# A change to a kernel

A Trainium2 kernel in raw Bass for eight cores. Each change is traced through the code before it is run; then its result is given, and at the end why.

## The inputs

From the reference program:

~~~python
D_MODEL = 1024
BATCH = 1
SEQ = 2048
DEPTH = 1
MEM_LEN = 256
EXPAND = 2
D_MIX = EXPAND * D_MODEL
D_CONV = 3 * D_MIX // 8
D_GMLP = 3 * D_MIX // 8
D_XATT = D_MIX - D_CONV - D_GMLP
N_XHEADS = 4
XHEAD_DIM = D_XATT // N_XHEADS
CONV_WIDTH = 31
N_CONV_GROUPS = D_CONV // 128
CHUNK = 128
GMLP_HEAD = 128
N_GMLP_HEADS = D_GMLP // GMLP_HEAD
ALPHA = (2.0 * DEPTH) ** 0.25
BETA = (8.0 * DEPTH) ** -0.25
LN_EPS = 1e-5
D_IN_PROJ = 3 * D_CONV + 3 * D_GMLP + 2 * D_XATT
kernel_name = "hybrid_conv_gmlp_memxattn_deepnorm"
_drawn_inputs = setup_inputs
def setup_inputs(seed: int = 0) -> dict:
    key = jax.random.key(seed)
    ks = jax.random.split(key, 20)
    f32 = jnp.float32
    L = DEPTH
    nrm = lambda k, shp: jax.random.normal(k, shp, f32)
    return {
        "x": nrm(ks[0], (BATCH, SEQ, D_MODEL)),
        "mem": nrm(ks[1], (BATCH, MEM_LEN, D_MODEL)),
        "w_in": nrm(ks[2], (L, D_MODEL, D_IN_PROJ)) * D_MODEL ** -0.5,
        "b_in": 0.02 * nrm(ks[3], (L, D_IN_PROJ)),
        "conv_w": nrm(ks[4], (L, CONV_WIDTH, D_CONV)) * CONV_WIDTH ** -0.5,
        "conv_b": 0.02 * nrm(ks[5], (L, D_CONV)),
        "conv_ln_g": 1.0 + 0.05 * nrm(ks[6], (L, D_CONV)),
        "conv_ln_b": 0.02 * nrm(ks[7], (L, D_CONV)),
        "gmlp_ln_g": 1.0 + 0.05 * nrm(ks[8], (L, D_GMLP)),
        "gmlp_ln_b": 0.02 * nrm(ks[9], (L, D_GMLP)),
        "gmlp_ws": nrm(ks[10], (L, N_GMLP_HEADS, CHUNK, CHUNK)) * CHUNK ** -0.5,
        "gmlp_bs": 1.0 + 0.05 * nrm(ks[11], (L, N_GMLP_HEADS, CHUNK)),
        "w_kv": nrm(ks[12], (L, D_MODEL, 2 * D_XATT)) * D_MODEL ** -0.5,
        "b_kv": 0.02 * nrm(ks[13], (L, 2 * D_XATT)),
        "w_out": nrm(ks[14], (L, D_MIX, D_MODEL)) * (D_MIX ** -0.5) * BETA,
        "b_out": 0.02 * nrm(ks[15], (L, D_MODEL)),
        "ln_g": 1.0 + 0.05 * nrm(ks[16], (L, D_MODEL)),
        "ln_b": 0.02 * nrm(ks[17], (L, D_MODEL)),
    }
def setup_inputs(seed=0):
    import zlib
    import numpy as np
    out = dict(_drawn_inputs(seed))
    spreads = {}
    factors = {'mem': 3.901,
     'b_in': 8.0,
     'conv_b': 8.0,
     'conv_ln_g': 22.166,
     'conv_ln_b': 59.451,
     'gmlp_ln_g': 37.279,
     'gmlp_ln_b': 198.394,
     'gmlp_bs': 25.392,
     'w_kv': 3.712,
     'b_kv': 49.342,
     'b_out': 18.961,
     'ln_b': 2.881}
    for name, (base, spread) in spreads.items():
        noise = np.random.default_rng([zlib.crc32(name.encode()), seed]).standard_normal(out[name].shape)
        drawn = base * np.exp(spread * noise) if base else spread * noise
        out[name] = __import__('jax').numpy.asarray(drawn.astype(out[name].dtype))
    for name, factor in factors.items():
        out[name] = (out[name] * factor).astype(out[name].dtype)
    return out
~~~

## The kernel

This version passes the check below. Parts that the changes do not touch are left out, as marked.

~~~python
from contextlib import ExitStack
import numpy as np
import concourse.bass as bass
from concourse import mybir
P = 128
CORES = 8
HALO = 32
F32 = mybir.dt.float32
F32R = mybir.dt.float32r
ACT = mybir.ActivationFunctionType
ALU = mybir.AluOpType
AX = mybir.AxisListType
def panel_order(n_out):
    order = []
    for p in range(3):
        order += [("glu", p), ("a", p)]
    order += [("k", 0), ("k", 1), ("q", 0), ("q", 1), ("x_gate", 0), ("x_gate", 1), ("mem_v", 0), ("mem_v", 1)]
    for kind in ("v", "u", "gmlp_gate", "conv_gate"):
        order += [(kind, p) for p in range(3)]
    return order + [("out", n) for n in range(n_out)]
FIRST = {"a": 0, "glu": 6, "conv_gate": 12, "u": 18, "v": 24, "gmlp_gate": 30, "q": 36, "x_gate": 40}
FIRST_KV = {"k": 0, "mem_v": 4}
Y_FIRST = [12, 14, 6, 8, 10, 0, 2, 4]
def layer(nc, x, x_rows, mem, weights, columns, ws, bias_rows, out_rows, out):
    KD, XW = x.shape[1:]
    OWN, D = x_rows.shape
    MEM = mem.shape[2]
    NH = ws.shape[1]
    DC = NH * P
    NG = DC // P
    DX = bias_rows.shape[1] - 2 * DC
    NX = DX // P
    T = OWN // P
    MC = MEM // P
    HALF = 512
    LAST, _, PW = weights.shape
    PC = PW // KD
    N_OUT = (2 * DC + DX) // PC
    IN = LAST - N_OUT
    NC_IN = (6 * DC + 2 * DX) // P
    KV = 2 * NX
    NV = NC_IN + KV + 5 * NG
    TAPS = (columns.shape[1] - NV - 1) // NG
    ALPHA = 2.0 ** 0.25
    EPS = 1e-5
    SCALE = float(P) ** -0.5
    C2 = DC // 2
    KH = KD // 2
    assert NG == 6 and NH == 6 and NX == 4 and KD == 8 and T == 2 and MC == 2 and D == 2 * HALF
    assert TAPS - 1 <= HALO and XW == HALO + OWN and OWN == PC and MEM == PC and PW == 2 * D
    panels = panel_order(N_OUT)
    assert len(panels) == LAST
    first, y_first = FIRST, Y_FIRST
    GATES = 3
    WARM = 18
    LATE = 3
    side = {9: [("row_sum", 0)], 10: [("score", 0)], 11: [("score", 1)], 14: [("p_turn", 0)], 15: [("p_turn", 1)],
            16: [("attend", 0)], 17: [("attend", 1)], 21: [("mix", 0)], 22: [("mix", 1)], 23: [("mix", 2)],
            IN: [("c_turn", 0), ("c_turn", 1)], IN + 1: [("c_spread", 0)]}
    PAIR_USES = [s for j in sorted(side) for s in side[j]]
    use_of = {k: u for u, k in enumerate(PAIR_USES)}
    tap_ops = iter([(g, k) for g in range(NG) for k in range(TAPS + 1)])
    TAP_COUNTS = [9, 9, 9, 9, 9, 10, 10, 10, 9, 8, 9, 13, 12, 10, 9, 9, 11, 9, 8, 4, 4, 2]
    assert sum(TAP_COUNTS) == NG * (TAPS + 1)
    tap_plan = {2 + i: [next(tap_ops) for _ in range(n)] for i, n in enumerate(TAP_COUNTS)}
    WR = 3
    PIECES = {0: (1, 1, 2, 2, 1, 1), 1: (2, 2, 2, 2), 2: (4, 4)}
    XQ = len(PIECES[0])
    pieces_of = lambda j: len(PIECES[j]) if j in PIECES else 1
    pieces_to = lambda j: sum(pieces_of(i) for i in range(j + 1))
    k_piece = lambda j, n: slice(sum(PIECES[j][:n]), sum(PIECES[j][:n + 1]))
    def piece(j, n, part="all"):
        k = k_piece(j, n) if j in PIECES else slice(0, KD)
        at, width = k.start * PC, (k.stop - k.start) * PC
        cut = at + (3 * width // 8 if j < 5 or j == LAST - 1 else 7 * width // 8 if j < IN else 6 * width // 8)
        return {"all": slice(at, at + width), "gpsimd": slice(at, cut), "vector": slice(cut, at + width)}[part]
    OUT_PARTS = [(t, slice(half * HALF, (half + 1) * HALF)) for t in range(T) for half in range(2)]
    APART = OUT_PARTS[1]
    QUARTER = HALF // 2
    LAST_QUARTERS = [slice(HALF + q * QUARTER, HALF + (q + 1) * QUARTER) for q in range(2)]
    ctx = ExitStack()
    with ctx:
        def sb(name, shape, dt=F32, where=ctx):
            return where.enter_context(nc.sbuf_tensor(name, shape, dt))
        def sem(name):
            return ctx.enter_context(nc.semaphore(name))
        PS = ctx.enter_context(nc.psum_tensor("banks", [P, 8, HALF], F32))
# ... lines 88 to 101 left out
        ident = sb("ident", [P, P])
# ... lines 103 to 108 left out
        N_LN = 3 * T
        bn = sb("bn", [P, N_LN, 4, 6])
        mv = sb("mean_var", [P, N_LN, 2])
        ve = sb("var_eps", [P, N_LN])
        rstd = sb("rstd", [P, N_LN])
# ... lines 114 to 121 left out
        ws_low = sb("ws_lower", [P, NH, P], F32, early)
        early.close()
        yp = sb("y_split", [P, N_OUT, 2, 2 * OWN], F32R)
        early = ExitStack()
        kt = sb("k_split", [P, 2, NX, MEM], F32R, early)
        early.close()
        mixed = sb("mix_scaled", [P, 2, 2, T, P])
        gated = sb("gate_tmp", [P, GATES, 2, OWN])
        early = ExitStack()
        x_hi = sb("x_hi", [P, KD, XW], F32R, early)
        x_lo = sb("x_lo", [P, KD, XW], F32R, early)
        early.close()
        out_bc = sb("out_rows", [P, 3, D])
# ... lines 135 to 142 left out
        vec_col = lambda k, c: cols[:, NC_IN + KV + k * NG + c:NC_IN + KV + k * NG + c + 1]
        CONV_B, CONV_G, CONV_BETA, GMLP_G, GMLP_BETA = range(5)
# ... lines 145 to 148 left out
        PAIR = 2 * 2 * MC * OWN
        p_part = lambda part, p: qpv[:, p * PAIR + part * PAIR // 2:p * PAIR + (part + 1) * PAIR // 2].rearrange(
            "p (h c s) -> p h c s", h=2, c=MC)
        q_part = lambda part, hd: qpv[:, PAIR + (hd * 2 + part) * OWN:PAIR + (hd * 2 + part + 1) * OWN]
        v_part = lambda part, t: qpv[:, (part * T + t) * DC:(part * T + t + 1) * DC]
        y_part = lambda part, n: yp[:, n, part, :].rearrange("p (c s) -> p c s", c=2)
        y_pair = lambda n: y[:, y_first[n]:y_first[n] + 2, :]
        c_norm = h[:, :, 0:OWN]
        def pair_of(kind, i):
            p = use_of[(kind, i)] % 2
            return PS[:, 2 * p:2 * p + 2, :]
        def bank_of(j, c=0):
            if j < 6:
                return PS[:, 4 + (2 * j + c) % 3, 0:XW]
            return PS[:, 4 + (j - 6) % 3, :].rearrange("p (c s) -> p c s", c=2)
        out_bank = lambda t, half: PS[:, ((6, 4), (5, 7))[t][half], :]
        quarter_bank = lambda q: out_bank(0, q)[:, 0:QUARTER]
        acc = [PS[:, 7, k * OWN:(k + 1) * OWN] for k in range(2)]
        mix_sums = lambda p: pair_of("mix", p).rearrange("p a (t n s) -> p a t n s", t=T, n=2)
        x_landed = [sem(f"x{n}_landed") for n in range(XQ)]
        mem_landed, rows_landed = sem("memory_landed"), sem("residual_landed")
        w_landed = [sem(f"w_landed{s}") for s in range(WR)]
        piece_landed = {(j, n): sem(f"panel{j}_piece{n}_landed") for j in PIECES for n in range(pieces_of(j))}
        cols_landed, ws_landed = sem("columns_landed"), sem("ws_landed")
        bias_landed, out_rows_landed = sem("bias_rows_landed"), sem("out_rows_landed")
        stored = sem("out_stored")
# ... lines 175 to 187 left out
        vm_added, vm_hi, vm_split = sem("memory_v_biased"), sem("memory_v_hi"), sem("memory_v_split")
        v_added, v_ready = sem("v_biased"), sem("v_ready")
        ln_stats, ln_mean, ln_var, ln_rstd = sem("ln_stats"), sem("ln_mean_var"), sem("ln_var_eps"), sem("ln_rstd")
        v_normed, vn_hi = sem("v_normed"), sem("v_norm_hi")
        vn_split = [sem("v_norm_split_by_gpsimd"), sem("v_norm_split_by_vector")]
        u_ready, gg_ready, gate_ready = sem("u_ready"), sem("gmlp_gate_ready"), sem("conv_gate_ready")
        mix_done, mix_scaled, mix_gated = sem("mixed"), sem("mix_scaled"), sem("mix_times_u")
        scored, max_ready, nmax_ready = sem("scored"), sem("score_max_ready"), sem("neg_max_ready")
        exp_done, inv_ready = sem("exp_done"), sem("inv_sums_ready")
        p_ready = sem("probs_ready")
        p_turned, p_hi, p_split = sem("probs_turned"), sem("probs_hi"), sem("probs_split")
        pv_done, attended = sem("pv_done"), sem("attended")
        c_turned, c_widened, c_spread = sem("conv_turned"), sem("conv_moments_wide"), sem("conv_moments_spread")
        c_centred, c_normed, c_act = sem("conv_centred"), sem("conv_normed"), sem("conv_activated")
        gate_used = sem("gate_tmp_used")
        y_hi_ready, y_split = sem("y_hi_ready"), sem("y_split_ready")
# ... lines 204 to 206 left out
        LN_V, LN_C, LN_O = 0, T, 2 * T
        STATS_V, STATS_C = 3 * T, 3 * T + 2 * T
        def landed(j, n):
            if j in PIECES:
                return piece_landed[j, n], 16
            return w_landed[j % WR], 16 * sum(i not in PIECES for i in range(j % WR, j + 1, WR))
        def bank_released(j):
            kind, p = panels[j]
            return {"glu": (sig_ready, 2 * (p + 1)), "a": (h_raw, 2 * (p + 1)), "k": (k_split, 2 * (p + 1)),
                    "q": (q_split, 2 * (p + 1)), "x_gate": (x_gate_ready, 2 * (p + 1)), "mem_v": (vm_added, p + 1),
                    "v": (v_added, p + 1), "u": (u_ready, 2 * (p + 1)), "gmlp_gate": (gg_ready, 2 * (p + 1)),
                    "conv_gate": (gate_ready, 2 * (p + 1))}[kind]
        def chunk_released(n):
            kind, p = panels[n // 2]
            return (sig_ready if kind == "glu" else h_raw), 2 * p + n % 2 + 1
        def pair_released(u):
            kind, i = PAIR_USES[u]
            return {"row_sum": (bias_ready, NH), "score": (exp_done, i + 1), "p_turn": (p_split, i + 1),
                    "attend": (attended, i + 1), "mix": (mix_scaled, 4 * (i + 1)),
                    "c_turn": (ln_stats, STATS_V + 2 * (i + 1)), "c_spread": (c_normed, 1)}[kind]
        def y_final(n):
            return (attended, n + 1) if n < 2 else (gate_used, n - 1)
        block = ctx.enter_context(nc.Block())
        @block.sync
        def _(sp):
            def load_piece(j, n):
                e = piece(j, n)
                sp.dma_start(wstage[:, j % WR, e], weights[j][:, e]).then_inc(landed(j, n)[0], 16)
            def load_w(j):
                if j >= WR:
                    sp.wait_ge(w_lo_pool, pieces_to(j - WR))
                    sp.wait_ge(w_lo_dve, pieces_to(j - WR))
                for n in range(pieces_of(j)):
                    load_piece(j, n)
# ... lines 241 to 263 left out
            for n, (t, e) in enumerate(OUT_PARTS):
                if (t, e) == APART:
                    sp.wait_ge(apart_done, 1)
                else:
                    sp.wait_ge(ln_done, sum(part != APART for part in OUT_PARTS[:n + 1]))
                sp.dma_start(out[t * P:(t + 1) * P, e], rows[:, t, e]).then_inc(stored, 16)
            sp.wait_ge(stored, len(OUT_PARTS) * 16)
        @block.tensor
        def _(pe):
            def product(dst, terms):
                for n, (w, v) in enumerate(terms):
                    m = pe.matmul(dst, w, v, start=(n == 0), stop=(n == len(terms) - 1))
                return m
            def three(w, v, steps):
                return [(w(a, k), v(b, k)) for k in range(steps) for a, b in ((0, 0), (0, 1), (1, 0))]
# ... lines 279 to 329 left out
            def side_stage(kind, i):
# ... lines 331 to 366 left out
                elif kind == "mix":
                    for split in vn_split:
                        pe.wait_ge(split, 1)
                    for c in range(2):
                        hd = 2 * i + c
                        for t in range(T):
                            m = product(mix_sums(i)[:, c, t, :, :],
                                        [(v_part(a, t)[:, hd * P:(hd + 1) * P], wst[:, :, hd, :]) for a in range(2)])
                    m.then_inc(mix_done, 1)
                elif kind == "c_turn":
                    pe.wait_ge(conv_summed, NG)
                    for c in range(NG):
                        m = pe.transpose(dst[:, c // 3, c % 3 * P:(c % 3 + 1) * P],
                                         c_norm[:, c, i * P:(i + 1) * P], ident[:])
                    m.then_inc(c_turned, 1)
                elif kind == "c_spread":
                    pe.wait_ge(c_widened, 2)
                    for n in range(2):
                        for t in range(T):
                            m = pe.transpose(dst[:, 0, (n * T + t) * P:(n * T + t + 1) * P], mixed[:, 0, n, t, :], ident[:])
                    m.then_inc(c_spread, 1)
            def project_out(n, t, e, d, first_n=0, last_n=N_OUT - 1):
                s = (IN + n) % WR
                panel = whl[:, s, :, :].rearrange("p h (c n) -> p h c n", c=2)
                for c in range(2):
                    yh, yl = (y_part(a, n)[:, c, t * P:(t + 1) * P] for a in range(2))
                    wh, wl = (panel[:, b, c, e] for b in range(2))
                    pe.matmul(d, yh, wh, start=(n == first_n and c == 0), stop=False)
                    pe.matmul(d, yh, wl, start=False, stop=False)
                    m = pe.matmul(d, yl, wh, start=False, stop=(n == last_n and c == 1))
                return m
            def project_half(n, t, half):
                last_n = N_OUT - LATE - 1 if (t, half) == (T - 1, 1) else N_OUT - 1
                return project_out(n, t, slice(half * HALF, (half + 1) * HALF), out_bank(t, half), last_n=last_n)
            def out_operands(n):
                pe.wait_ge(w_lo_pool, pieces_to(IN + n))
                pe.wait_ge(w_lo_dve, pieces_to(IN + n))
                pe.wait_ge(y_split, n + 1)
            pe.wait_ge(const_ready, 1)
            for n in range(WARM):
# ... lines 407 to 437 left out
        def _(act):
            def hi_piece(j, n):
                e = piece(j, n)
                act.wait_ge(*landed(j, n))
                act.copy(whl[:, j % WR, 0, e], wstage[:, j % WR, e]).then_inc(w_hi, 1)
            def weight_hi(j):
                if j >= WR:
                    act.wait_ge(panel_done, j - WR + 1)
                for n in range(pieces_of(j)):
                    hi_piece(j, n)
            def evacuate(j):
# ... lines 449 to 456 left out
                for c in range(2):
# ... lines 458 to 467 left out
                    if kind == "k":
                        act.activation(kt[:, 0, 2 * p + c, :], src, ACT.Identity, bias=bias).then_inc(k_hi, 1)
                    elif kind == "q":
                        act.activation(q_part(0, 2 * p + c), src, ACT.Identity, bias=bias).then_inc(q_hi, 1)
                    elif kind == "x_gate":
                        act.activation(y[:, 12 + 2 * p + c, :], src, ACT.Silu, bias=bias).then_inc(x_gate_ready, 1)
                    elif kind == "u":
                        act.activation(y[:, 6 + 2 * p + c, :], src, ACT.Gelu_apprx_tanh, bias=bias).then_inc(u_ready, 1)
                    elif kind == "gmlp_gate":
                        act.activation(gated[:, p, c, :], src, ACT.Silu, bias=bias).then_inc(gg_ready, 1)
                    else:
                        act.activation(y[:, 2 * p + c, :], src, ACT.Silu, bias=bias).then_inc(gate_ready, 1)
            def x_hi_piece(n):
                k = k_piece(0, n)
                act.wait_ge(x_landed[n], 16)
                act.copy(x_hi[:, k, :], x_stage[:, k, :]).then_inc(x_hi_ready, 1)
            def exponentials(i):
                act.wait_ge(nmax_ready, i + 1)
                for c in range(2):
                    for t in range(T):
                        hd = 2 * i + c
                        m = act.activation(probs[:, i, c * T + t, :], pair_of("score", i)[:, c, t * MEM:(t + 1) * MEM],
                                           ACT.Exp, bias=nmx[:, hd, t:t + 1], scale=SCALE, accum_out=sums[:, hd, t:t + 1])
                m.then_inc(exp_done, 1)
            def normalise_probs(i):
                act.wait_ge(inv_ready, i + 1)
                for n in range(2 * T):
                    hd, t = 2 * i + n // T, n % T
                    m = act.activation(probs[:, i, n, :], probs[:, i, n, :], ACT.Identity, scale=inv[:, hd, t:t + 1])
                m.then_inc(p_ready, 1)
            def memory_v_hi(p):
                act.wait_ge(vm_added, p + 1)
                act.copy(vm[:, 0, :, p * PC:(p + 1) * PC], vm_full(p)).then_inc(vm_hi, 1)
            def probs_hi(i):
                act.wait_ge(p_turned, i + 1)
                act.copy(p_part(0, i), pair_of("p_turn", i).rearrange("p h (c s) -> p h c s", c=MC)).then_inc(p_hi, 1)
            def v_norm_hi(t):
                act.wait_ge(v_normed, t + 1)
                act.wait_ge(pv_done, 2)
                act.copy(v_part(0, t), v_act[:, t, :]).then_inc(vn_hi, 1)
            def y_hi(n):
                act.wait_ge(*y_final(n))
                act.copy(y_part(0, n), y_pair(n)).then_inc(y_hi_ready, 1)
            def conv_silu(p):
                act.wait_ge(c_normed, 1)
                act.wait_ge(gate_used, p + 1)
                for c in range(2):
                    g = 2 * p + c
                    act.activation(gated[:, p, c, :], c_norm[:, g, :], ACT.Silu, bias=vec_col(CONV_BETA, g),
                                   scale=vec_col(CONV_G, g)).then_inc(c_act, 1)
            act.wait_ge(const_ready, 1)
            act.activation(primed[:], ones[:, 0:1].bitcast(F32), ACT.Sigmoid)
            for n in range(XQ):
                x_hi_piece(n)
                hi_piece(0, n)
# ... lines 523 to 527 left out
            for j in range(IN):
# ... lines 529 to 537 left out
                if j == 2:
                    act.wait_ge(mem_landed, 16)
                    for k in (slice(0, KH), slice(KH, KD)):
                        act.copy(mem_parts[:, 0, k, :], mem_stage[:, k, :]).then_inc(mem_hi, 1)
                elif j == 6:
                    act.wait_ge(msk, 1)
                    act.copy(wst[:, 0, :, :], ws_low[:]).then_inc(ws_hi, 1)
                elif j == 11:
                    exponentials(0)
# ... lines 547 to 553 left out
                    y_hi(0)
                elif j == 18:
                    y_hi(1)
                elif j == 19:
                    for t in range(T):
                        v_norm_hi(t)
                elif j in (24, 25):
                    y_hi(j - 22)
            y_hi(4)
            weight_hi(IN + WR)
            weight_hi(IN + WR + 1)
            conv_silu(0)
            conv_silu(1)
            y_hi(5)
# ... lines 568 to 576 left out
            act.activation(rows[:, t, e], rows[:, t, e], ACT.Identity,
                           scale=rstd[:, LN_O + t:LN_O + t + 1]).then_inc(apart_scaled, 1)
        @block.gpsimd
        def _(pool):
            def weight_lo(j):
                for n in range(pieces_of(j)):
                    e = piece(j, n, "gpsimd")
                    pool.wait_ge(w_hi, pieces_to(j - 1) + n + 1)
                    pool.tensor_tensor(whl[:, j % WR, 1, e], wstage[:, j % WR, e], whl[:, j % WR, 0, e].bitcast(F32),
                                       ALU.subtract).then_inc(w_lo_pool, 1)
            def inv_std(count, n, width):
                pool.wait_ge(ln_var, count)
                pool.tensor_tensor(rstd[:, n:n + width], ve[:, n:n + width], neg_half[:, 0:width], ALU.pow).then_inc(ln_rstd, 1)
            pool.memset(ident[:], 0.0).then_inc(idr, 1)
            pool.memset(neg_half[:], -0.5)
            pool.wait_ge(idr, 1)
            pool.affine_select(out=ident[:], in_=ident[:], compare_op=ALU.not_equal, fill=1.0, base=0,
                               pattern=[[-1, P]], channel_multiplier=1).then_inc(idr, 1)
            for j in range(WR):
                weight_lo(j)
            for j in range(IN):
                if j == 3:
                    pool.wait_ge(mem_hi, 1)
                    pool.tensor_tensor(mem_parts[:, 1, 0:KH, :], mem_stage[:, 0:KH, :], mem_parts[:, 0, 0:KH, :].bitcast(F32),
                                       ALU.subtract).then_inc(mem_split[0], 1)
                weight_lo(j + WR)
                if j == 5:
                    pool.wait_ge(ws_landed, 16)
                    pool.affine_select(out=ws_low[:], in_=ws_nat[:], compare_op=ALU.is_ge, fill=0.0, base=0,
                                       pattern=[[0, NH], [1, P]], channel_multiplier=-1).then_inc(msk, 1)
                elif j == 7:
                    pool.wait_ge(ws_hi, 1)
                    pool.tensor_tensor(wst[:, 1, :, :], ws_low[:], wst[:, 0, :, :].bitcast(F32), ALU.subtract).then_inc(ws_split, 1)
                elif j in (12, 13):
                    p = j - 12
                    pool.wait_ge(vm_hi, p + 1)
                    e = slice(p * PC, (p + 1) * PC)
                    pool.tensor_tensor(vm[:, 1, :, e], vm_full(p), vm[:, 0, :, e].bitcast(F32),
                                       ALU.subtract).then_inc(vm_split, 1)
                elif j == 18:
                    inv_std(1, LN_V, T)
                elif j == 19:
                    pool.wait_ge(vn_hi, 1)
                    pool.tensor_tensor(v_part(1, 0), v_act[:, 0, :], v_part(0, 0).bitcast(F32),
                                       ALU.subtract).then_inc(vn_split[0], 1)
                elif 21 <= j < 24:
                    p = j - 21
                    pool.wait_ge(mix_scaled, 4 * (p + 1))
                    pool.wait_ge(u_ready, 2 * (p + 1))
                    u = y[:, 6 + 2 * p:8 + 2 * p, :]
                    pool.tensor_tensor(u, mixed[:, p % 2].rearrange("p c t s -> p c (t s)"), u, ALU.mult).then_inc(mix_gated, 1)
                elif j == 25:
                    inv_std(2, LN_C, T)
            for j in range(IN + WR, LAST):
                weight_lo(j)
            for t in range(T):
                inv_std(3 + t, LN_O + t, 1)
                if t == APART[0]:
                    e = APART[1]
                    pool.wait_ge(apart_scaled, 1)
                    pool.tensor_tensor(rows[:, t, e], rows[:, t, e], lnb_bc[:, e], ALU.add).then_inc(apart_done, 1)
        @block.vector
        def _(dve):
            def lo_piece(j, n):
                e = piece(j, n, "vector")
                dve.wait_ge(w_hi, pieces_to(j - 1) + n + 1)
                dve.tensor_tensor(whl[:, j % WR, 1, e], wstage[:, j % WR, e], whl[:, j % WR, 0, e].bitcast(F32),
                                  ALU.subtract).then_inc(w_lo_dve, 1)
            def weight_lo(j):
                for n in range(pieces_of(j)):
                    lo_piece(j, n)
            def x_lo_piece(n):
                k = k_piece(0, n)
                dve.wait_ge(x_hi_ready, n + 1)
                dve.tensor_tensor(x_lo[:, k, :], x_stage[:, k, :], x_hi[:, k, :].bitcast(F32), ALU.subtract).then_inc(x_split, 1)
            def evacuate(j):
                kind, p = panels[j]
                if kind == "a":
                    for c in range(2):
                        g = 2 * p + c
                        dve.wait_ge(*((half_done, j + 1) if c == 0 else (panel_done, j + 1)))
                        dve.wait_ge(sig_ready, g + 1)
                        dve.scalar_tensor_tensor(h[:, g, :], bank_of(j, c), b_in_col(first["a"] + g), sig(p)[:, c, :],
                                                 ALU.add, ALU.mult).then_inc(h_raw, 1)
                    dve.wait_ge(h_raw, 2 * (p + 1))
                    old = h[:, 2 * p:2 * p + 2, 0:HALO]
                    dve.tensor_scalar(old, old, keep_col, None, ALU.mult).then_inc(h_ready, 1)
                elif kind in ("k", "q"):
                    hi, split = (k_hi, k_split) if kind == "k" else (q_hi, q_split)
                    dve.wait_ge(hi, 2 * (p + 1))
                    for c in range(2):
# ... lines 668 to 672 left out
                        dve.scalar_tensor_tensor(part(1), bank_of(j)[:, c, :], bias, part(0).bitcast(F32),
                                                 ALU.add, ALU.subtract).then_inc(split, 1)
                elif kind == "mem_v":
                    dve.wait_ge(panel_done, j + 1)
                    dve.wait_ge(bias_landed, 16)
                    dve.tensor_tensor(vm_full(p), bank_of(j), bmv_bc[:, p * PC:(p + 1) * PC].rearrange(
                        "p (o e) -> p o e", o=1).to_broadcast([P, MC, PC]), ALU.add).then_inc(vm_added, 1)
                elif kind == "v":
                    dve.wait_ge(panel_done, j + 1)
                    dve.wait_ge(vm_split, 2)
                    dve.tensor_tensor(v_act[:, :, p * PC:(p + 1) * PC], bank_of(j), bv_bc[:, p * PC:(p + 1) * PC].rearrange(
                        "p (o e) -> p o e", o=1).to_broadcast([P, T, PC]), ALU.add).then_inc(v_added, 1)
            def gmlp_gate(p):
                dve.wait_ge(gg_ready, 2 * (p + 1))
                dve.wait_ge(mix_gated, p + 1)
                y_p = y[:, 6 + 2 * p:8 + 2 * p, :]
                dve.tensor_tensor(y_p, y_p, gated[:, p], ALU.mult).then_inc(gate_used, 1)
            def tap(g, k):
                if k == TAPS:
                    dve.wait_ge(tap_done, TAPS * (g + 1))
                    dve.tensor_tensor(c_norm[:, g, :], acc[1], even_sum[:], ALU.add).then_inc(conv_summed, 1)
                    return
                src, w = h[:, g, HALO - TAPS + 1 + k:HALO - TAPS + 1 + k + OWN], cw[:, g, k:k + 1]
                if k == 0:
                    dve.wait_ge(h_ready, g // 2 + 1)
                    if g > 0:
                        dve.wait_ge(conv_summed, g)
                    dve.tensor_scalar(acc[0], src, w, vec_col(CONV_B, g), ALU.mult, ALU.add).then_inc(tap_done, 1)
                elif k == 1:
                    dve.tensor_scalar(acc[1], src, w, None, ALU.mult).then_inc(tap_done, 1)
                else:
                    dve.wait_ge(tap_done, TAPS * g + k - 1)
                    dve.scalar_tensor_tensor(even_sum[:] if k == TAPS - 1 else acc[k % 2], src, w, acc[k % 2],
                                             ALU.mult, ALU.add).then_inc(tap_done, 1)
            def moments(n, count, parts, stats):
                dve.wait_ge(ln_stats, stats)
                for t in range(T):
                    dve.bn_aggr(mv[:, n + t, :], bn[:, n + t, 0:parts, :]).then_inc(ln_mean, 1)
                dve.wait_ge(ln_mean, count)
                dve.tensor_scalar(ve[:, n:n + T], mv[:, n:n + T, 1], EPS, None, ALU.add).then_inc(ln_var, 1)
            def v_statistics(p):
                dve.wait_ge(v_ready, p + 1)
                for t in range(T):
                    dve.bn_stats(bn[:, LN_V + t, p, :], v_act[:, t, p * PC:(p + 1) * PC]).then_inc(ln_stats, 1)
            def score_max(i):
                dve.wait_ge(scored, i + 1)
                two = slice(2 * i, 2 * i + 2)
                dve.tensor_reduce(mx[:, two, :].rearrange("p h t -> p (h t)"),
                                  pair_of("score", i).rearrange("p a (t m) -> p (a t) m", t=T), AX.X, ALU.max).then_inc(max_ready, 1)
                dve.wait_ge(max_ready, i + 1)
                dve.tensor_scalar(nmx[:, two, :], mx[:, two, :], -SCALE, None, ALU.mult).then_inc(nmax_ready, 1)
            def inverse_sums(i):
                dve.wait_ge(exp_done, i + 1)
                dve.reciprocal(inv[:, 2 * i:2 * i + 2, :], sums[:, 2 * i:2 * i + 2, :]).then_inc(inv_ready, 1)
            def probs_lo(i):
                dve.wait_ge(p_hi, i + 1)
                dve.tensor_tensor(p_part(1, i), pair_of("p_turn", i).rearrange("p h (c s) -> p h c s", c=MC),
                                  p_part(0, i).bitcast(F32), ALU.subtract).then_inc(p_split, 1)
            def attention_gate(i):
                dve.wait_ge(pv_done, i + 1)
                dve.wait_ge(x_gate_ready, 2 * (i + 1))
                y_p = y[:, 12 + 2 * i:14 + 2 * i, :]
                dve.tensor_tensor(y_p, pair_of("attend", i)[:, 0, :].rearrange("p (c s) -> p c s", c=2), y_p,
                                  ALU.mult).then_inc(attended, 1)
            def mix_scale(p):
                dve.wait_ge(mix_done, p + 1)
                if p >= 2:
                    dve.wait_ge(mix_gated, p - 1)
                for n in range(2):
                    for c in range(2):
                        hd = 2 * p + c
                        dst = mixed[:, p % 2, c]
                        if n == 0:
                            dve.scalar_tensor_tensor(dst, mix_sums(p)[:, c, :, 0, :], vec_col(GMLP_G, hd),
                                                     mix_bias[:, hd:hd + 1, :].to_broadcast([P, T, P]),
                                                     ALU.mult, ALU.add).then_inc(mix_scaled, 1)
                        else:
                            dve.wait_ge(mix_scaled, 4 * p + c + 1)
                            dve.scalar_tensor_tensor(dst, mix_sums(p)[:, c, :, 1, :], vec_col(GMLP_G, hd), dst,
                                                     ALU.mult, ALU.add).then_inc(mix_scaled, 1)
            def y_lo(n):
                dve.wait_ge(y_hi_ready, n + 1)
                dve.tensor_tensor(y_part(1, n), y_pair(n), y_part(0, n).bitcast(F32), ALU.subtract).then_inc(y_split, 1)
            def conv_gate(p):
                dve.wait_ge(c_act, 2 * (p + 1))
                dve.wait_ge(gate_ready, 2 * (p + 1))
                y_p = y[:, 2 * p:2 * p + 2, :]
                dve.tensor_tensor(y_p, y_p, gated[:, p], ALU.mult).then_inc(gate_used, 1)
            dve.memset(ones[:].bitcast(F32), 1.0).then_inc(const_ready, 1)
            for n in range(XQ):
                x_lo_piece(n)
                lo_piece(0, n)
            for j in range(1, WR):
                weight_lo(j)
            dve.wait_ge(cols_landed, 16)
            for j in range(IN):
# ... lines 769 to 772 left out
                if j == 3:
                    dve.wait_ge(mem_hi, 2)
                    dve.tensor_tensor(mem_parts[:, 1, KH:KD, :], mem_stage[:, KH:KD, :], mem_parts[:, 0, KH:KD, :].bitcast(F32),
                                      ALU.subtract).then_inc(mem_split[1], 1)
                elif j in (10, 11):
                    score_max(j - 10)
                if j == 10:
                    dve.wait_ge(row_sum, 1)
                    dve.wait_ge(bias_landed, 16)
                    for hd in range(NH):
                        dve.scalar_tensor_tensor(mix_bias[:, hd, :],
                                                 pair_of("row_sum", 0)[:, hd // 3, hd % 3 * P:(hd % 3 + 1) * P],
                                                 vec_col(GMLP_BETA, hd), bs_bc[:, hd * P:(hd + 1) * P],
                                                 ALU.mult, ALU.add).then_inc(bias_ready, 1)
                elif j == 12:
                    inverse_sums(0)
# ... lines 789 to 801 left out
                elif j == 18:
                    y_lo(0)
                    dve.wait_ge(ln_rstd, 1)
                    for t in range(T):
                        dve.tensor_scalar(v_act[:, t, :], v_act[:, t, :], mv[:, LN_V + t, 0:1], rstd[:, LN_V + t:LN_V + t + 1],
                                          ALU.subtract, ALU.mult).then_inc(v_normed, 1)
                elif j == 19:
                    y_lo(1)
                    dve.wait_ge(vn_hi, 2)
                    dve.tensor_tensor(v_part(1, 1), v_act[:, 1, :], v_part(0, 1).bitcast(F32),
                                      ALU.subtract).then_inc(vn_split[1], 1)
                if 21 <= j < 24:
                    mix_scale(j - 21)
                if 22 <= j < 25:
                    gmlp_gate(j - 22)
                if j == 25:
                    y_lo(2)
                if j == 1:
                    weight_lo(WR)
                if j > 0:
                    weight_lo(j + WR)
                for g, k in taps[len(taps) // 2:]:
                    tap(g, k)
            y_lo(3)
            y_lo(4)
            for t in range(T):
                dve.wait_ge(c_turned, t + 1)
                for n in range(2):
                    dve.bn_stats(bn[:, LN_C + t, n, :], pair_of("c_turn", t)[:, n, 0:C2]).then_inc(ln_stats, 1)
            moments(LN_C, 2 * T, 2, STATS_C)
            dve.tensor_copy(mixed[:, 0, 0], mv[:, LN_C:LN_C + T, 0:1].to_broadcast([P, T, P])).then_inc(c_widened, 1)
            dve.wait_ge(ln_rstd, 2)
            dve.tensor_copy(mixed[:, 0, 1], rstd[:, LN_C:LN_C + T].rearrange("p (t o) -> p t o", o=1)
                            .to_broadcast([P, T, P])).then_inc(c_widened, 1)
            weight_lo(IN + WR)
            dve.wait_ge(c_spread, 1)
            spread = pair_of("c_spread", 0)[:, 0:1, :].rearrange("p o (n s) -> p o n s", n=2)
            dve.tensor_tensor(c_norm, c_norm, spread[:, :, 0, :].to_broadcast([P, NG, OWN]), ALU.subtract).then_inc(c_centred, 1)
            dve.wait_ge(c_centred, 1)
            dve.tensor_tensor(c_norm, c_norm, spread[:, :, 1, :].to_broadcast([P, NG, OWN]), ALU.mult).then_inc(c_normed, 1)
            weight_lo(IN + WR + 1)
            conv_gate(0)
# ... lines 844 to 851 left out
            for t in range(T):
                dve.scalar_tensor_tensor(rows[:, t, :], rows[:, t, :], ALPHA, bout_bc, ALU.mult, ALU.add).then_inc(res_ready, 1)
            for j in range(IN + WR + 3, LAST):
                weight_lo(j)
# ... lines 856 to 860 left out
            for t in range(T):
# ... lines 862 to 867 left out
                for part, (e, bank) in enumerate(parts):
                    dve.wait_ge(out_ready, 1 if t == 0 else part + 2)
                    if e == LAST_QUARTERS[0]:
                        dve.wait_ge(res_summed, 1)
# ... lines 872 to 877 left out
                dve.wait_ge(ln_stats, n_stats)
                dve.bn_aggr(mv[:, n, :], bn[:, n, 0:D // width, :]).then_inc(ln_mean, 1)
                dve.wait_ge(ln_mean, 2 * T + t + 1)
                dve.tensor_scalar(ve[:, n:n + 1], mv[:, n, 1:2], EPS, None, ALU.add).then_inc(ln_var, 1)
# ... lines 882 to 891 left out
def kernel(x, mem, w_in, b_in, conv_w, conv_b, conv_ln_g, conv_ln_b, gmlp_ln_g, gmlp_ln_b, gmlp_ws, gmlp_bs,
# ... lines 893 to 897 left out
    S, D = x.shape
    own = S // CORES
    DC, DX = conv_w.shape[1], w_kv.shape[1] // 2
    PC = 2 * P
    def k_first(v):
        return v.reshape(-1, P, v.shape[1]).transpose(1, 0, 2)
    def panel(kind, p):
        if kind == "out":
            return k_first(w_out[Y_FIRST[p] * P:Y_FIRST[p] * P + PC])
        w, c = (w_kv, FIRST_KV[kind]) if kind in FIRST_KV else (w_in, FIRST[kind])
        return k_first(w[:, c * P + p * PC:c * P + (p + 1) * PC])
# ... lines 909 to 933 left out
    args = [nc.dram_tensor(n, arrays[0][n].shape, mybir.dt.from_np(arrays[0][n].dtype), kind="ExternalInput").ap()
            for n in ("in_x", "in_x_rows", "in_mem", "in_weights", "in_columns", "in_ws", "in_bias_rows", "in_out_rows")]
    out = nc.dram_tensor("out_y", (own, D), F32, kind="ExternalOutput").ap()
# ... lines 937 to 940 left out
~~~

## The check

Each version is built for the chip and then run in the instruction-level simulator with its race detector on. The run must end, and the outputs must be finite and agree with the reference within bounds. A version can fail by a data race, a semaphore race, a deadlock, NaN or inf, wrong values, a read of memory that it has not written, or a refusal by the build. The simulator fills memory that was never written with NaN and refuses most reads of bytes that still belong to an earlier tile. The race detector takes semaphore waits and drains, with what follows from them, as order. Queue order serves between TensorE's matmuls and transposes, except in the row-tile case below; on another engine it does not order a compute instruction's write after an earlier compute instruction's read, whatever the distance. It also counts as data races, when nothing orders them, two engines on one PSUM bank and 32-partition quadrant, reads included; two matmuls from different row tiles of one tiling mode into one bank and quadrant; and two Pool instructions in which different Q7 cores both read or both write the same 16 partitions, the cores being counted from each operand's start partition. A wait on an engine's compute instruction covers its earlier compute instructions. Most reads of SBUF or PSUM bytes last written under another tensor's name are refused, padding included.

## Change 1, to the kernel above

~~~diff
--- before.py
+++ after.py
@@ -50,7 +50,7 @@
     assert TAPS - 1 <= HALO and XW == HALO + OWN and OWN == PC and MEM == PC and PW == 2 * D
     panels = panel_order(N_OUT)
     assert len(panels) == LAST
-    first, y_first = FIRST, Y_FIRST
+    first = FIRST
     GATES = 3
     WARM = 18
     LATE = 3
@@ -125,7 +125,8 @@
         early = ExitStack()
         kt = sb("k_split", [P, 2, NX, MEM], F32R, early)
         early.close()
-        mixed = sb("mix_scaled", [P, 2, 2, T, P])
+        wide = sb("conv_moments", [P, 2, T, P])
+        half_mixed = sb("half_mixed", [P, 2, T, P])
         gated = sb("gate_tmp", [P, GATES, 2, OWN])
         early = ExitStack()
         x_hi = sb("x_hi", [P, KD, XW], F32R, early)
@@ -152,7 +153,7 @@
         q_part = lambda part, hd: qpv[:, PAIR + (hd * 2 + part) * OWN:PAIR + (hd * 2 + part + 1) * OWN]
         v_part = lambda part, t: qpv[:, (part * T + t) * DC:(part * T + t + 1) * DC]
         y_part = lambda part, n: yp[:, n, part, :].rearrange("p (c s) -> p c s", c=2)
-        y_pair = lambda n: y[:, y_first[n]:y_first[n] + 2, :]
+        y_flat = lambda part, n: yp[:, n, part, :].rearrange("p (c t s) -> p c t s", c=2, t=T)
         c_norm = h[:, :, 0:OWN]
         def pair_of(kind, i):
             p = use_of[(kind, i)] % 2
@@ -165,6 +166,12 @@
         quarter_bank = lambda q: out_bank(0, q)[:, 0:QUARTER]
         acc = [PS[:, 7, k * OWN:(k + 1) * OWN] for k in range(2)]
         mix_sums = lambda p: pair_of("mix", p).rearrange("p a (t n s) -> p a t n s", t=T, n=2)
+        conv_out = lambda p: PS[:, (2, 3, 1)[p], :]
+        def y_bank(n):
+            if 2 <= n < 5:
+                return mix_sums(n - 2)[:, :, :, 0, :]
+            flat = pair_of("attend", n)[:, 0, :] if n < 2 else conv_out(n - 5)
+            return flat.rearrange("p (c t s) -> p c t s", c=2, t=T)
         x_landed = [sem(f"x{n}_landed") for n in range(XQ)]
         mem_landed, rows_landed = sem("memory_landed"), sem("residual_landed")
         w_landed = [sem(f"w_landed{s}") for s in range(WR)]
@@ -191,7 +198,7 @@
         v_normed, vn_hi = sem("v_normed"), sem("v_norm_hi")
         vn_split = [sem("v_norm_split_by_gpsimd"), sem("v_norm_split_by_vector")]
         u_ready, gg_ready, gate_ready = sem("u_ready"), sem("gmlp_gate_ready"), sem("conv_gate_ready")
-        mix_done, mix_scaled, mix_gated = sem("mixed"), sem("mix_scaled"), sem("mix_times_u")
+        mix_done, mix_scaled, u_gated = sem("mixed"), sem("mix_scaled"), sem("u_times_gate")
         scored, max_ready, nmax_ready = sem("scored"), sem("score_max_ready"), sem("neg_max_ready")
         exp_done, inv_ready = sem("exp_done"), sem("inv_sums_ready")
         p_ready = sem("probs_ready")
@@ -222,7 +229,7 @@
         def pair_released(u):
             kind, i = PAIR_USES[u]
             return {"row_sum": (bias_ready, NH), "score": (exp_done, i + 1), "p_turn": (p_split, i + 1),
-                    "attend": (attended, i + 1), "mix": (mix_scaled, 4 * (i + 1)),
+                    "attend": (y_split, i + 1), "mix": (y_split, i + 3),
                     "c_turn": (ln_stats, STATS_V + 2 * (i + 1)), "c_spread": (c_normed, 1)}[kind]
         def y_final(n):
             return (attended, n + 1) if n < 2 else (gate_used, n - 1)
@@ -383,7 +390,7 @@
                     pe.wait_ge(c_widened, 2)
                     for n in range(2):
                         for t in range(T):
-                            m = pe.transpose(dst[:, 0, (n * T + t) * P:(n * T + t + 1) * P], mixed[:, 0, n, t, :], ident[:])
+                            m = pe.transpose(dst[:, 0, (n * T + t) * P:(n * T + t + 1) * P], wide[:, n, t, :], ident[:])
                     m.then_inc(c_spread, 1)
             def project_out(n, t, e, d, first_n=0, last_n=N_OUT - 1):
                 s = (IN + n) % WR
@@ -507,13 +514,12 @@
                 act.copy(v_part(0, t), v_act[:, t, :]).then_inc(vn_hi, 1)
             def y_hi(n):
                 act.wait_ge(*y_final(n))
-                act.copy(y_part(0, n), y_pair(n)).then_inc(y_hi_ready, 1)
+                act.copy(y_flat(0, n), y_bank(n)).then_inc(y_hi_ready, 1)
             def conv_silu(p):
                 act.wait_ge(c_normed, 1)
-                act.wait_ge(gate_used, p + 1)
                 for c in range(2):
                     g = 2 * p + c
-                    act.activation(gated[:, p, c, :], c_norm[:, g, :], ACT.Silu, bias=vec_col(CONV_BETA, g),
+                    act.activation(conv_out(p)[:, c * OWN:(c + 1) * OWN], c_norm[:, g, :], ACT.Silu, bias=vec_col(CONV_BETA, g),
                                    scale=vec_col(CONV_G, g)).then_inc(c_act, 1)
             act.wait_ge(const_ready, 1)
             act.activation(primed[:], ones[:, 0:1].bitcast(F32), ACT.Sigmoid)
@@ -621,10 +627,10 @@
                                        ALU.subtract).then_inc(vn_split[0], 1)
                 elif 21 <= j < 24:
                     p = j - 21
-                    pool.wait_ge(mix_scaled, 4 * (p + 1))
+                    pool.wait_ge(gg_ready, 2 * (p + 1))
                     pool.wait_ge(u_ready, 2 * (p + 1))
                     u = y[:, 6 + 2 * p:8 + 2 * p, :]
-                    pool.tensor_tensor(u, mixed[:, p % 2].rearrange("p c t s -> p c (t s)"), u, ALU.mult).then_inc(mix_gated, 1)
+                    pool.tensor_tensor(u, gated[:, p], u, ALU.mult).then_inc(u_gated, 1)
                 elif j == 25:
                     inv_std(2, LN_C, T)
             for j in range(IN + WR, LAST):
@@ -683,10 +689,10 @@
                     dve.tensor_tensor(v_act[:, :, p * PC:(p + 1) * PC], bank_of(j), bv_bc[:, p * PC:(p + 1) * PC].rearrange(
                         "p (o e) -> p o e", o=1).to_broadcast([P, T, PC]), ALU.add).then_inc(v_added, 1)
             def gmlp_gate(p):
-                dve.wait_ge(gg_ready, 2 * (p + 1))
-                dve.wait_ge(mix_gated, p + 1)
-                y_p = y[:, 6 + 2 * p:8 + 2 * p, :]
-                dve.tensor_tensor(y_p, y_p, gated[:, p], ALU.mult).then_inc(gate_used, 1)
+                dve.wait_ge(u_gated, p + 1)
+                dve.wait_ge(mix_scaled, 4 * (p + 1))
+                u = y[:, 6 + 2 * p:8 + 2 * p, :].rearrange("p c (t s) -> p c t s", t=T)
+                dve.tensor_tensor(y_bank(p + 2), y_bank(p + 2), u, ALU.mult).then_inc(gate_used, 1)
             def tap(g, k):
                 if k == TAPS:
                     dve.wait_ge(tap_done, TAPS * (g + 1))
@@ -731,33 +737,30 @@
             def attention_gate(i):
                 dve.wait_ge(pv_done, i + 1)
                 dve.wait_ge(x_gate_ready, 2 * (i + 1))
-                y_p = y[:, 12 + 2 * i:14 + 2 * i, :]
-                dve.tensor_tensor(y_p, pair_of("attend", i)[:, 0, :].rearrange("p (c s) -> p c s", c=2), y_p,
-                                  ALU.mult).then_inc(attended, 1)
+                gate = y[:, 12 + 2 * i:14 + 2 * i, :].rearrange("p c (t s) -> p c t s", t=T)
+                dve.tensor_tensor(y_bank(i), y_bank(i), gate, ALU.mult).then_inc(attended, 1)
             def mix_scale(p):
                 dve.wait_ge(mix_done, p + 1)
-                if p >= 2:
-                    dve.wait_ge(mix_gated, p - 1)
                 for n in range(2):
                     for c in range(2):
                         hd = 2 * p + c
-                        dst = mixed[:, p % 2, c]
+                        part = half_mixed[:, c]
                         if n == 0:
-                            dve.scalar_tensor_tensor(dst, mix_sums(p)[:, c, :, 0, :], vec_col(GMLP_G, hd),
+                            dve.scalar_tensor_tensor(part, mix_sums(p)[:, c, :, 0, :], vec_col(GMLP_G, hd),
                                                      mix_bias[:, hd:hd + 1, :].to_broadcast([P, T, P]),
                                                      ALU.mult, ALU.add).then_inc(mix_scaled, 1)
                         else:
                             dve.wait_ge(mix_scaled, 4 * p + c + 1)
-                            dve.scalar_tensor_tensor(dst, mix_sums(p)[:, c, :, 1, :], vec_col(GMLP_G, hd), dst,
+                            dve.scalar_tensor_tensor(y_bank(p + 2)[:, c], mix_sums(p)[:, c, :, 1, :], vec_col(GMLP_G, hd), part,
                                                      ALU.mult, ALU.add).then_inc(mix_scaled, 1)
             def y_lo(n):
                 dve.wait_ge(y_hi_ready, n + 1)
-                dve.tensor_tensor(y_part(1, n), y_pair(n), y_part(0, n).bitcast(F32), ALU.subtract).then_inc(y_split, 1)
+                dve.tensor_tensor(y_flat(1, n), y_bank(n), y_flat(0, n).bitcast(F32), ALU.subtract).then_inc(y_split, 1)
             def conv_gate(p):
                 dve.wait_ge(c_act, 2 * (p + 1))
                 dve.wait_ge(gate_ready, 2 * (p + 1))
-                y_p = y[:, 2 * p:2 * p + 2, :]
-                dve.tensor_tensor(y_p, y_p, gated[:, p], ALU.mult).then_inc(gate_used, 1)
+                gate = y[:, 2 * p:2 * p + 2, :].rearrange("p c (t s) -> p c t s", t=T)
+                dve.tensor_tensor(y_bank(p + 5), y_bank(p + 5), gate, ALU.mult).then_inc(gate_used, 1)
             dve.memset(ones[:].bitcast(F32), 1.0).then_inc(const_ready, 1)
             for n in range(XQ):
                 x_lo_piece(n)
@@ -829,9 +832,9 @@
                 for n in range(2):
                     dve.bn_stats(bn[:, LN_C + t, n, :], pair_of("c_turn", t)[:, n, 0:C2]).then_inc(ln_stats, 1)
             moments(LN_C, 2 * T, 2, STATS_C)
-            dve.tensor_copy(mixed[:, 0, 0], mv[:, LN_C:LN_C + T, 0:1].to_broadcast([P, T, P])).then_inc(c_widened, 1)
+            dve.tensor_copy(wide[:, 0], mv[:, LN_C:LN_C + T, 0:1].to_broadcast([P, T, P])).then_inc(c_widened, 1)
             dve.wait_ge(ln_rstd, 2)
-            dve.tensor_copy(mixed[:, 0, 1], rstd[:, LN_C:LN_C + T].rearrange("p (t o) -> p t o", o=1)
+            dve.tensor_copy(wide[:, 1], rstd[:, LN_C:LN_C + T].rearrange("p (t o) -> p t o", o=1)
                             .to_broadcast([P, T, P])).then_inc(c_widened, 1)
             weight_lo(IN + WR)
             dve.wait_ge(c_spread, 1)
~~~

### Trace

1. The hunks in order.
 - `first = FIRST`; the local `y_first` goes.
 - `mixed` [P,2,2,T,P] becomes `wide` [P,2,T,P] and `half_mixed` [P,2,T,P].
 - `y_pair` goes; `y_flat` is a 4-D view of `yp`.
 - New `conv_out(p)` (banks 2, 3, 1) and `y_bank(n)` (PSUM views).
 - Semaphore `mix_gated` becomes `u_gated`.
 - `pair_released`: attend becomes `(y_split, i + 1)`, mix becomes `(y_split, i + 3)`.
 - `c_spread` reads `wide`.
 - `y_hi` copies from `y_bank`; `conv_silu` writes `conv_out` and drops its `gate_used` wait.
 - Pool multiplies `u` by `gated`, after `gg_ready` and `u_ready`.
 - `gmlp_gate`, `attention_gate` and `conv_gate` work in place in `y_bank`.
 - `mix_scale` goes through `half_mixed`, drops its `mix_gated` wait and writes its result to PSUM.
 - `y_lo` reads `y_bank`; the widening copies write `wide`.

2. Space: `mixed` was 2·2·2·128·4 = 4096 bytes per partition. `wide` and `half_mixed` are 2048 each, so nothing grows.

3. Pair numbering. `PAIR_USES` runs row_sum 0, score 1 and 2, p_turn 3 and 4, attend 5 and 6, mix 7, 8 and 9, c_turn 10 and 11, c_spread 12. Even uses have banks 0 and 1, odd uses banks 2 and 3. So mix 0 takes banks 2,3; mix 1 banks 0,1; mix 2 banks 2,3 again. The predecessor of mix 2 (use 9) in its banks is use 7, mix 0.

4. Operands of `mix_scale`. At n = 1 the inputs are `mix_sums(p)[:, c, :, 1, :]` in PSUM and `part` in SBUF, with a pointer scalar in SBUF; the output is fp32 in PSUM. That is one PSUM tensor input. The Trainium skill's PSUM page allows VectorE 4-byte writes there and at most one PSUM tensor input. The gates likewise pair one PSUM input with one SBUF input, and `y_lo` reads `y_bank` from PSUM and `y_flat` from SBUF. Shapes are [P,2,2,128] on every side. Pool's new operands, `gated` and `u`, are both SBUF. Legal.

5. Does the n = 1 write into the n = 0 columns race with the earlier read of them? The reader is the n = 0 instruction of the same `c`. `dve.wait_ge(mix_scaled, 4 * p + c + 1)` waits for exactly that one: for p = 0 the values are 1 and 2, for p = 2 they are 9 and 10. The same wait orders the read of `part`.

6. Does `half_mixed` get rewritten before `mix_scale(p)` has read it, now that the `mix_gated` wait is gone? `TAP_COUNTS` ends 4, 4, 2 for j = 21, 22, 23. Before j = 21 there are 182 operations, 5·32 + 22, so j = 21 holds taps 22 to 25 of group 5, j = 22 taps 26 to 29, j = 23 taps 30 and 31. The second half at j = 21 (24, 25) is issued after `mix_scale(0)`. Tap 26 waits `tap_done` ≥ 155 + 25, so tap 24 is done, and with it the earlier reads. Tap 30 at j = 23 waits for tap 28, issued after `mix_scale(1)`. The loop over first halves falls in the omitted lines before `if j == 3`; if it stands there, this closes.

7. Pool and `u`. At j = 21, p = 0 it waits `gg_ready` ≥ 2 and `u_ready` ≥ 2. The u panels are 17 to 19 and the gmlp_gate panels 20 to 22, so ACT writes both on its way, and no new reader of `gated` meets a later writer, as `conv_silu` no longer writes it. `gmlp_gate` waits `u_gated`, which orders its read of `u`.

8. Who must run before mix 2? `pair_released(7)` used to give `(mix_scaled, 4)`, met by DVE at j = 21. It now gives `(y_split, 3)`. `y_split` is incremented only in `y_lo`, once a call, so the value 3 needs `y_lo(2)`. The printed calls are `y_lo(0)` at DVE j = 18, `y_lo(1)` at 19, and `if j == 25: y_lo(2)`, then 3 and 4 after the loop.

9. Can DVE reach j = 25 without mix 2? At j = 23, `if 21 <= j < 24: mix_scale(j - 21)` calls `mix_scale(2)`, whose first line is `dve.wait_ge(mix_done, p + 1)`, that is 3. The only increment of `mix_done` is one per mix stage, `m.then_inc(mix_done, 1)`. The third comes from PE's mix 2, in `side` entry 23.

10. Close the loop with values. DVE at j = 23: `mix_done` is 2, 3 is wanted. PE before mix 2: `y_split` is 2, 3 is wanted. The third `y_split` lies in DVE's stream at j = 25, behind the blocked wait. ACT's `y_hi(2)` at j = 24 could supply `y_hi_ready` = 3, since `gate_used` ≥ 1 comes from `gmlp_gate(0)` at DVE j = 22, but that does not move DVE past `mix_scale(2)`. The cycle does not depend on timing.

11. Could an omitted line break the cycle? The head of `side_stage`, where `pair_released` would be used, is left out. Two pairs alternate and the function gives the release of a use, so the wait for use 9 must be on use 7 to protect banks 2,3. Omitted DVE lines between the j = 12 and j = 18 branches cannot hold `y_lo(2)`: its call is printed at j = 25, and mix 0 is not scaled until j = 21.

12. Attend releases are different. Mix 0 (use 7) follows attend 0 and wants `y_split` ≥ 1, from DVE j = 18; mix 1 follows attend 1 and wants 2, from j = 19. Both precede the DVE waits at j = 21 and 22, so these two proceed. C_turn 0 wants 4 and c_turn 1 wants 5, from `y_lo(3)` and `y_lo(4)`, which DVE issues before its `c_turned` waits. Only mix 2 is out of order.

13. Conv banks. `conv_silu` waits `c_normed`, after DVE has finished with c_turn in banks 0 to 3 and with the spread in bank 0. `conv_out` 0 and 1 take banks 2 and 3, which no printed later PE stage writes. `conv_gate` waits for both `c_act` increments of its pair. No conflict shows before the stall.

14. The `wide` copies write disjoint halves, and PE reads them after `c_widened` ≥ 2. The omitted users of `y_first` or `y_pair`, if any, cannot be judged.

15. Weighing: the first failure to be met is the circular wait between PE's mix 2 (`y_split` ≥ 3) and DVE's `mix_scale(2)` (`mix_done` ≥ 3). It is certain on every schedule, given that the omitted stage head calls `pair_released` for the use two before. No race found precedes it. The forecast is that the run stops in a deadlock near panel 23.

Verdict before the run: it deadlocks (chance of passing: 4 in 100).

### Result

The version deadlocked.

~~~text
DeadlockException: Deadlock detected!
simulate(): machine quiescent with 22 timeline(s) still parked — deadlock:
  core 0 I-154: parked on SemWait { wait: SyncWait { sync_type: semaphore, id: 143, ant_name: Some("panel_done"), wait_mode: sem_ge_imm, wait_value: Some(26), wait_reg: None }, receive_overhead_ns: 0 }
  core 0 I-1563: parked on SemWait { wait: SyncWait { sync_type: semaphore, id: 193, ant_name: Some("y_split_ready"), wait_mode: sem_ge_imm, wait_value: Some(3), wait_reg: None }, receive_overhead_ns: 12 }
  core 0 I-2151: parked on SemWait { wait: SyncWait { sync_type: semaphore, id: 143, ant_name: Some("panel_done"), wait_mode: sem_ge_imm, wait_value: Some(25), wait_reg: None }, receive_overhead_ns: 8 }
  core 0 I-2305: parked on SemWait { wait: SyncWait { sync_type: semaphore, id: 140, ant_name: Some("w_hi_ready"), wait_mode: sem_ge_imm, wait_value: Some(37), wait_reg: None }, receive_overhead_ns: 35 }
[cut]
~~~

## Trying a fix

Steps 8 to 10 found it: I-1563, on `y_split_ready` at 3, is PE before mix 2. The waits on `panel_done` 25 and 26 and `w_hi_ready` 37 follow; DVE's line is likely cut. The third `y_split` must precede `mix_scale(2)`, so `y_hi(2)` and `y_lo(2)` move to j = 23.

~~~diff
--- before.py
+++ after.py
@@ -564,6 +564,8 @@
                     for t in range(T):
                         v_norm_hi(t)
-                elif j in (24, 25):
-                    y_hi(j - 22)
+                elif j == 23:
+                    y_hi(2)
+                elif j == 25:
+                    y_hi(3)
             y_hi(4)
             weight_hi(IN + WR)
@@ -814,10 +816,10 @@
                     dve.tensor_tensor(v_part(1, 1), v_act[:, 1, :], v_part(0, 1).bitcast(F32),
                                       ALU.subtract).then_inc(vn_split[1], 1)
+                if j == 23:
+                    y_lo(2)
                 if 21 <= j < 24:
                     mix_scale(j - 21)
                 if 22 <= j < 25:
                     gmlp_gate(j - 22)
-                if j == 25:
-                    y_lo(2)
                 if j == 1:
                     weight_lo(WR)
~~~

`gate_used` 1 comes from DVE at j = 22, so ACT can run `y_hi(2)` and DVE `y_lo(2)` before `mix_scale(2)`; PE then gets `y_split` 3. ACT parks on `panel_done` 25, so its j = 23 needs no mix 2. C_turn still gets 4 and 5 after the loop. Remaining risks are a race on `half_mixed` or in the conv banks that the stall hid, and an early write to `yp` over shared space. None shows in printed lines. Chance of passing: 84 in 100.

The patched version passed the check.

The run confirms that the two moves end the stall and that no race hidden by it is reported. The patched version was not run on a chip. The patch cures the fault and keeps the change's PSUM banks. It adds an order: at j = 23 DVE waits for ACT's `y_hi(2)` before `mix_scale(2)`. Neither hunk was tested alone. That ACT's wait belongs to j = 24 rests on left-out loop lines.

## Why change 1 failed

The rule is that a wait can be met only if no earlier wait in the incrementing engine's queue needs what it holds back; the order comes from the code. The Trainium skill's page on debugging hangs names an unsatisfiable set of semaphore waits as a cause. Before the change, `pair_released` gave mix 0's release as `(mix_scaled, 4)`, which DVE supplies at j = 21, ahead of its wait for the third `mix_done`. A chip would hang too (not run).

The trace in hindsight. The forecast was right, by the real cause; steps 8 to 10 decided it. The result settles step 11's doubt, which rested on the omitted head of `side_stage`. The printed `out_operands(2)` waits for `y_split` ≥ 3 too, but `panel_done` is still short of 25, so the parked wait comes before the output products and fits mix 2. One clause of step 10 does not hold: ACT's `y_hi(2)` at j = 24 could not supply `y_hi_ready` = 3, because the message fits ACT parked on `panel_done` 25 ahead of it, behind PE's mix 2. By that reading moving `y_lo(2)` alone would not have been enough; the verdict does not rest on the clause. Steps 6 and 13 lean on omitted lines, and the first run stopped before it could test all of them. The patched version's pass shows no race there, though its `y_lo(2)` also orders `half_mixed` before `mix_scale(2)`.

To carry over. When a buffer's release moves to a later consumer's semaphore, find where that increment is issued and check that no wait ahead of it on the same engine, or on an engine that feeds it, needs the stage being released.
